# A change to a kernel

A Trainium2 kernel in raw Bass. Each change is traced through the code before it is run; then its result is given, and at the end why.

## The inputs

From the reference program:

~~~python
D_MODEL = 1024
BATCH = 1
SEQ = 512
DEPTH = 2
CHUNK = 64
Q_BLOCK = 128
HEAD_DIM = 64
HEADS_FOX = 6
HEADS_SB = 5
HEADS_DSA = 5
IDX_HEADS = 8
IDX_DIM = 64
DSA_TOPK_MAX = 256
D_FF = 4 * D_MODEL
PLE_DIM = 256
ROPE_THETA = 10000.0
LN_EPS = 1e-5
N_BRANCH = 3
NEG = -1e30
DEEPNORM_ALPHA = (2 * DEPTH) ** 0.25
DEEPNORM_BETA = (8 * DEPTH) ** -0.25
W_FOX = HEADS_FOX * HEAD_DIM
W_SB = HEADS_SB * HEAD_DIM
W_DSA = HEADS_DSA * HEAD_DIM
IN_SPLITS = (W_FOX, W_FOX, W_FOX, HEADS_FOX,
             W_SB, W_SB, W_SB,
             W_DSA, HEAD_DIM, HEAD_DIM,
             IDX_HEADS * IDX_DIM, IDX_DIM, IDX_HEADS,
             N_BRANCH * D_MODEL)
C_IN = sum(IN_SPLITS)
D_NSA = 512
D_LRU = 512
D_CONV = 512
D_MIX = D_NSA + D_LRU + D_CONV
N_HEADS = D_NSA // HEAD_DIM
N_KV = 2
N_REP = N_HEADS // N_KV
KV_W = N_KV * HEAD_DIM
L_CMP = 32
S_CMP = 16
CMP_HIDDEN = 256
L_SLC = 64
K_SEL = 16
WINDOW = 512
LRU_BLOCKS = 8
LRU_BLOCK_W = D_LRU // LRU_BLOCKS
LRU_CONV = 4
def setup_inputs(seed=0):
    out = dict(first_inputs(seed))
    for name, value in second_inputs(seed + 1).items():
        if name != "x":
            out[name + "_2"] = value
    return out
def setup_inputs(seed=0):
    import zlib
    import numpy as np
    out = dict(_drawn_inputs(seed))
    spreads = {}
    factors = {'b_forget': 2.748,
     'norm_g_2': 3.154,
     'b_gate_2': 22.011,
     'cmp_pos_2': 8.0,
     'lru_b_a_2': 25.983,
     'lru_b_i_2': 8.0,
     'conv_dw_b_2': 5.063,
     'conv_ln_g_2': 8.0,
     'conv_ln_b_2': 8.0,
     'final_g_2': 8.051,
     'lru_conv_b_2': 2.795}
    for name, (base, spread) in spreads.items():
        noise = np.random.default_rng([zlib.crc32(name.encode()), seed]).standard_normal(out[name].shape)
        drawn = base * np.exp(spread * noise) if base else spread * noise
        out[name] = __import__('jax').numpy.asarray(drawn.astype(out[name].dtype))
    for name, factor in factors.items():
        out[name] = (out[name] * factor).astype(out[name].dtype)
    return out
~~~

## The kernel

This version passes the check below. Parts that the changes do not touch are left out, as marked.

~~~python
from contextlib import ExitStack
import math
import numpy as np
import concourse.bass as bass
from concourse import mybir
F32 = mybir.dt.float32
F32R = mybir.dt.float32r
BF16 = mybir.dt.bfloat16
I32 = mybir.dt.int32
ALU = mybir.AluOpType
ACT = mybir.ActivationFunctionType
AX = mybir.AxisListType.X
# ... lines 13 to 43 left out
C_QA = 7 * P
C_QB = C_QA + 6
C_KA = C_QB + 6
# ... lines 47 to 54 left out
B_OUTL, B_OUTC, B_OUTN = 48, 52, 56
B_UNITS = 60
B_GROUPS = B_UNITS // SLOTS
# ... lines 58 to 68 left out
def plan(nc, ctx):
    S = Plan()
    S.nc = nc
# ... lines 72 to 76 left out
    S.raw = [at(f"w_raw{s}", [P, W], F32, 4 * s) for s in range(SLOTS)]
    S.wh = [at(f"w_hi{s}", [P, W], F32R, 16 + 4 * s) for s in range(SLOTS)]
    S.wl = [at(f"w_lo{s}", [P, W], F32R, 32 + 4 * s) for s in range(SLOTS)]
    S.xh = at("x_hi", [P, KT * SEQ], F32R, 48)
    S.xl = at("x_lo", [P, KT * SEQ], F32R, 64)
    S.gates = at("gates", [P, 3 * KT * SEQ], F32, 80)
    S.ml = at("merged_lo", [P, KT * SEQ], F32R, 80)
    S.plep = at("ple_proj", [P, KT * SEQ], F32, 80)
    S.qkv = at("proj", [P, A_NPROJ * SEQ], F32, 96)
    S.t = at("ln_in", [P, KT * SEQ], F32, 96)
    S.yacc = at("ffn_sum", [P, KT * SEQ], F32, 96)
    S.praw = at("p_raw", [P, 2 * SEQ], F32, 112)
    S.ph = at("p_hi", [P, 2 * SEQ], F32R, 116)
    S.pl = at("p_lo", [P, 2 * SEQ], F32R, 120)
    S.r = [at(f"idx_relu{e}", [P, SEQ], F32, 96 + 2 * e) for e in range(2)]
    S.sacc = at("idx_sum", [P, 9 * P], F32, 100)
    S.nz = [at(f"neg_abs{e}", [P, n], F32, kb) for e, n, kb in ((0, 3 * P, WK + 16.5), (1, SEQ, 128))]
    S.score = at("idx_score", [P, 9 * P], F32, 140)
    S.dmask = at("sparse_mask", [P, 9 * P], BF16, 144.5)
    S.rh = at("rhs_hi", [P, KT * SEQ], F32R, 130)
    S.rl = at("rhs_lo", [P, KT * SEQ], F32R, 146)
    S.vt = at("v_tok", [P, QB * A_NVT * P], F32, 148)
    S.otok = at("o_tok", [P, QB * D], F32, 162)
    S.mh = at("merged_hi", [P, KT * SEQ], F32R, 162)
    S.cos = at("cos", [P, SEQ], F32, 178)
    S.sin = at("sin", [P, SEQ], F32, 180)
    S.con = at("constants", [P, C_N], F32, 182)
    S.ones = at("ones", [P, P], F32, 185.75)
    S.negones = at("neg_ones", [P, P], F32, 186.25)
    S.idb = at("ident_bf", [P, P], BF16, 186.75)
    S.causb = at("causal_bf", [P, P], BF16, 187)
    S.strictb = at("strict_bf", [P, P], BF16, 187.25)
    S.chunkb = at("chunk_bf", [P, P], BF16, 187.5)
    S.wk = [at(f"work{n}", [P, SEQ], F32, WK + 2 * n) for n in range(8)]
    S.sp = at("softplus_sum", [P, 11 * P], F32, WK + 6)
    S.stk_w = at("stick_weights", [P, 10 * P], F32, WK + 11.5)
    S.c = at("log_f_sum", [P, SEQ], F32, WK + 16)
# ... lines 114 to 117 left out
    S.prmA = small("params_a", DEPTH * PA_N)
    S.cur = small("params_cur", PA_N)
    S.nm = [small(f"neg_max{e}", 1) for e in range(4)]
    S.rs = [small(f"row_sum{e}", 1) for e in range(4)]
    S.rinv = [small(f"row_inv{e}", 1) for e in range(2)]
    S.top = [small(f"top8_{b}", 8) for b in range(3)]
    S.tick = small("tick", 32)
    S.eps = small("ln_eps", 1)
    S.res = at("residual", [P, KT * SEQ], F32, 80)
    S.q = at("b_q", [P, 4 * SEQ], F32, 96)
    S.kv = {n: at(f"b_{n}", [P, SEQ], F32, 104 + 2 * i) for i, n in enumerate(("kc", "ks", "kw", "vc", "vs", "vw", "gl"))}
    S.vbd = at("cmp_values", [P, 2 * 4 * HD], F32, 104)
    S.vtok = {"s": at("b_vs_tok", [P, SEQ], F32, 174.75), "w": at("b_vw_tok", [P, SEQ], F32, 112)}
    S.gate = at("b_gate_tok", [P, QB * 3 * B_HEADS], F32, 116)
    S.cmx, S.csum = (at(f"cmp_{n}", [P, QB * B_HEADS], F32, 116.5 + d) for n, d in (("max", 0), ("sum", 0.25)))
    S.mnh, S.mnl = at("nsa_hi", [P, 4 * SEQ], F32R, 96), at("nsa_lo", [P, 4 * SEQ], F32R, 104)
    S.zl, S.zc, S.zn = (at(f"silu_z_{n}", [P, 4 * SEQ], F32, 118 + 8 * i) for i, n in enumerate(("lru", "conv", "nsa")))
    S.uc = at("glu_out", [P, 4 * UC_W], F32, 142)
    S.ls = at("lru_tanh", [P, 4 * SEQ], F32, 142)
    S.ot2 = at("b_o_tok", [P, QB * 512], F32, 142)
    S.cacc = at("conv_sum", [P, 4 * SEQ], F32, 150.5)
    S.up = at("lru_in", [P, 4 * UP_W], F32, 158.5)
    S.la = at("lru_log_a", [P, 4 * SEQ], F32, 158.5)
    S.xc = at("lru_conv", [P, 4 * SEQ], F32, 166.75)
    S.xch, S.xcl = at("lru_conv_hi", [P, 4 * SEQ], F32R, 142), at("lru_conv_lo", [P, 4 * SEQ], F32R, 158.5)
    S.hkh, S.hkl = (at(f"cmp_hid_k_{n}", [P, 2 * NB2], F32R, 176.75 + d) for n, d in (("hi", 0), ("lo", 0.5)))
    S.kcb = at("cmp_keys", [P, HD], F32, 177.75)
    S.blk = [at(f"cmp_blocks_{n}", [P, 16 * NB2], F32, WK + 4 * i) for i, n in enumerate("kv")]
    S.lri, S.lrt = at("lru_i", [P, 4 * SEQ], F32, 48), at("lru_tmp", [P, 4 * SEQ], F32, 64)
    S.lnsq = [S.kv["vc"], S.kv["vw"]]
    S.hvh, S.hvl = (at(f"cmp_hid_v_{n}", [P, SEQ], F32R, WK + 2 * i) for i, n in ((1, "hi"), (2, "lo")))
    S.pos = at("positions", [P, SEQ], I32, WK + 8)
    S.prmB = at("params_b", [P, SEQ], F32, WK + 16)
    S.cmask = small("cmp_mask", QB * 32)
    S.curB = small("params_b_cur", PB_N)
    S.lam = [small(f"lam{n}", 4) for n in range(5)]
    S.rg = [small(f"gate_inv{e}", 1) for e in range(2)]
    S.eps2, S.halfpi, S.tiny = small("rms_eps", 1), small("half_pi", 1), small("tiny", 1)
    S.ps = [nc.alloc_psum_tensor(f"bank{n}", [P, SEQ], F32) for n in range(8)]
    S.X = S.ps[4:]
# ... lines 158 to 161 left out
    S.raw_landed, S.hi_ready, S.lo_ready = ring("raw_landed"), ring("hi_ready"), ring("lo_ready")
    S.unit_done, S.bank_free = ring("unit_done"), ring("bank_free")
    S.sem = sem
    S.con_landed = sem("con_landed")
    S.x_ready = sem("x_ready")
    S.scaled = sem("scaled")
    S.rot_ready = sem("rot_ready")
    S.rope_done = sem("rope_done")
    S.vt_ready = sem("vt_ready")
    S.vt_done = sem("vt_done")
    S.logf_in = sem("logf_in")
    S.logf_out = sem("logf_out")
    S.idx_ready = sem("idx_ready")
    S.relu_done = sem("relu_done")
    S.idx_acc = sem("idx_acc")
    S.mask_ready = sem("mask_ready")
    S.fox_staged = sem("fox_staged")
    S.fox_aug = sem("fox_aug")
    S.s_staged = sem("s_staged")
    S.d_staged = sem("d_staged")
    S.stk_z = sem("stk_z")
    S.stk_na = sem("stk_na")
    S.stk_ln = sem("stk_ln")
# ... lines 185 to 188 left out
    S.stk_oev = sem("stk_oev")
# ... lines 190 to 192 left out
    S.merge_x = sem("merge_x")
# ... lines 194 to 203 left out
    S.ffn_h = sem("ffn_h")
    S.p_landed = sem("p_landed")
    S.p_ready = sem("p_ready")
    S.y_ready = sem("y_ready")
# ... lines 208 to 259 left out
    S.first_out, S.first_added = sem("first_out"), sem("first_added")
    S.mc_y = sem("mc_y")
    S.mc_hi = sem("mc_hi")
    S.mc_ready = sem("mc_ready")
# ... lines 264 to 294 left out
def pe_unit(S, pe, u, g, out, rh, rl, ready=None, n0=0):
    s = u % SLOTS
    pe.wait_ge(S.lo_ready[s], g + 1)
    pe.wait_ge(S.bank_free[s], g + 1)
# ... lines 299 to 302 left out
    return S.last
def pe_tile(S, s, w, out, rh, rl, k, first, last, lo=0, hi=P):
    nc = S.nc
    wh, wl = (t[s][lo:hi, w * P:(w + 1) * P] for t in (S.wh, S.wl))
    xh, xl = (t[lo:hi, k * SEQ:(k + 1) * SEQ] if isinstance(k, int) else t[lo:hi, bass.ds(k * SEQ, SEQ)] for t in (rh, rl))
    nc.tensor.matmul(out, wh, xh, start=first, stop=False)
    nc.tensor.matmul(out, wh, xl, start=False, stop=False)
    S.last = nc.tensor.matmul(out, wl, xh, start=False, stop=last)
# ... lines 311 to 320 left out
            src = w_dram[bass.ds(g * SLOTS + s, 1), :, :].rearrange("a p n -> (a p) n")
            sp.dma_start(S.raw[s][:, :], src).then_inc(S.raw_landed[s], 16)
def pool_split(S, pool, s, g):
    pool.wait_ge(S.hi_ready[s], g + 1)
    S.nc.gpsimd.tensor_tensor(S.wl[s][:, :], S.raw[s][:, :], S.wh[s][:, :].bitcast(F32), ALU.subtract).then_inc(S.lo_ready[s], 1)
def pool_program(S, pool):
    nc = S.nc
    def splits(n, first):
        with pool.Fori(0, n) as g:
            for s in range(SLOTS):
                pool_split(S, pool, s, first + g)
    splits(DEPTH * A_GROUPS, 0)
    with pool.Fori(0, DEPTH) as L:
        gates = -(-B_BD // SLOTS)
        splits(gates, GB(L, 0))
        pool.wait_ge(S.xc_hi, L + 1)
        nc.gpsimd.tensor_tensor(S.xcl[:, :], S.xc[:, :], S.xch[:, :].bitcast(F32), ALU.subtract).then_inc(S.xc_split, 1)
        last = B_OUTL // SLOTS
        splits(last - gates, GB(L, gates * SLOTS))
        x4h, x4l = S.xh[:, 0:4 * SEQ], S.xl[:, 0:4 * SEQ]
        pool.wait_ge(S.lru_scanned, L + 1)
        nc.gpsimd.tensor_tensor(x4h, S.lrt[:, :], S.zl[:, :], ALU.mult)
# ... lines 343 to 349 stand in the diff
    return (S.X[2], S.ps[2])[n % 2]
def out_of(S, n):
    return (S.X[3], S.ps[3])[n % 2][:, 0:HD]
def attn_pe(S, pe, Z, n0, steps, ident, fill=None):
    nc = S.nc
    N = len(steps)
    def scores(n):
        if n >= 2:
            pe.wait_ge(Z.p, n0 + n - 1)
        for sem, count in steps[n].ready:
            pe.wait_ge(sem, count)
        for i, (lhsT, rhs, c, w) in enumerate(steps[n].qk):
            m = nc.tensor.matmul(S.X[n % 2][:, c:c + w], lhsT, rhs, start=(i == 0), stop=(i == len(steps[n].qk) - 1),
                                 skip_group_check=True)
        m.then_inc(Z.s, 1)
    def turn(n):
        pe.wait_ge(Z.p, n0 + n + 1)
        if n >= 2:
            pe.wait_ge(Z.ptc[n % 2], n0 + n // 2 * 2)
        o = turned(S, n)
        for k in range(steps[n].b + 1):
            m = nc.tensor.transpose(o[:, k * P:(k + 1) * P], S.wk[4 + n % 2][:, k * P:(k + 1) * P], ident)
# ... lines 372 to 444 left out
def fox_steps(S, L, i):
    steps = []
    for e in range(2):
        staged = ((S.fox_staged, L * 14 + i * 4 + 2 * e + 2), (S.fox_aug, L * 7 + i * 2 + e + 1))
        for b in range(QB):
            w = (b + 1) * P
            qk = [(S.wk[e][:, b * P:w], S.wk[2 + e][:, 0:w], 0, w), (S.idb[:, :], S.causb[:, :], b * P, P)]
            def v(k, e=e):
                return cols2(S.vt, k * A_NVT * P + V_FOX + e * HD, i, 2 * HD, HD)
            def norm(n, b=b, e=e):
                S.nc.vector.tensor_scalar(cols2(S.otok, b * D + e * HD, i, 2 * HD, HD), out_of(S, n),
# ... lines 456 to 458 left out
def cols2(t, c0, i, stride, w):
    return t[:, c0 + i * stride:c0 + i * stride + w] if isinstance(i, int) else t[:, bass.ds(i * stride + c0, w)]
def dsa_steps(S, heads):
    steps = []
    for h0, i, q, k in heads:
        for b in range(QB):
# ... lines 465 to 473 left out
            def norm(n, b=b, h0=h0, i=i):
                S.nc.vector.tensor_scalar(cols2(S.otok, b * D + (11 + h0) * HD, i, 2 * HD, HD), out_of(S, n),
# ... lines 476 to 489 left out
def stk_pe(S, pe, n0, h0, heads, fill=None):
# ... lines 491 to 500 left out
    def values(e):
        pe.wait_ge(S.stk_a, n0 + (e + 1) * QB)
        pe.wait_ge(S.stk_oev, h0 + e + 1)
# ... lines 504 to 511 left out
    for m in range(N):
# ... lines 513 to 523 left out
        nc.tensor.matmul(bank[:, 0:w], S.con[:, C_TRI:C_TRI + P], S.sp[:, sp_col(i, e):sp_col(i, e) + w], start=False,
# ... lines 525 to 551 left out
def stk_dve(S, dve, n0, h0, outs, between=None):
    nc = S.nc
    N = len(outs) * QB
    def output(e):
        dve.wait_ge(S.stk_o, h0 + e + 1)
        nc.vector.tensor_copy(outs[e], S.X[2][:, 0:QB * HD].rearrange("p (b d) -> p b d", b=QB)).then_inc(S.stk_oev, 1)
# ... lines 558 to 570 left out
    def softplus(m):
# ... lines 572 to 575 left out
        nc.vector.tensor_tensor(sp[:, 0:P], sp[:, 0:P], S.con[:, C_ST01:C_ST01 + P], ALU.mult).then_inc(S.stk_sp, 1)
# ... lines 577 to 593 left out
def stk_v(S, col, i):
    return lambda kt: cols2(S.vt, kt * A_NVT * P + col, i, 2 * HD, HD)
# ... lines 596 to 610 left out
def ln_act(S, act, n0, t, g, b, between=None):
# ... lines 612 to 619 left out
    for j in range(KT):
        act.wait_ge(S.ln_y, n0 * KT + j + 1)
        for o in (seq(S.xh, j), S.wk[4 + j % 4][:, :]):
# ... lines 623 to 626 left out
def ln_dve(S, dve, n0, t):
# ... lines 628 to 630 left out
    for j in range(KT):
        nc.vector.tensor_tensor(tiles[j], tiles[j], S.X[0][:, :], ALU.subtract).then_inc(S.ln_d, 1)
# ... lines 633 to 635 left out
    for j in range(KT + 2):
        if j < KT:
            nc.vector.tensor_tensor(tiles[j], tiles[j], S.wk[3][:, :], ALU.mult).then_inc(S.ln_y, 1)
        if j >= 2:
            q = j - 2
            dve.wait_ge(S.ln_hi, n0 * KT + q + 1)
            nc.vector.tensor_tensor(seq(S.xl, q), S.wk[4 + q % 4][:, :], seq(S.xh, q).bitcast(F32),
                                    ALU.subtract).then_inc(S.x_ready, 1)
# ... lines 644 to 648 left out
def gate_fill(S, pe, L, i, first, tiles):
    for x in tiles:
# ... lines 651 to 653 left out
        if k == 0:
            pe.wait_ge(S.lo_ready[s], GA(L, u, i) + 1)
            pe.wait_ge(S.bank_free[(u - 2) % SLOTS], GA(L, u - 2, i) + 2)
        pe_tile(S, s, k, S.ps[u % 2][:, :], S.xh, S.xl, k, k == 0, k == KT - 1)
        if k == KT - 1:
            S.last.then_inc(S.unit_done[s], 1)
SC0 = [None, 0, 2 * P, 5 * P]
def a_tensor(S, pe):
    nc = S.nc
    ident = S.con[:, C_ID:C_ID + P]
    with pe.Fori(0, DEPTH) as L:
        G = lambda u, i=0: L * A_GROUPS + u // SLOTS + i
        with pe.Fori(0, 6) as i:
            for u in range(SLOTS):
                pe_unit(S, pe, u, G(u, i), S.ps[u][:, :], S.xh, S.xl,
                        None if u else S.x_ready, L * 2 * KT).then_inc(S.unit_done[u], 1)
        for u in (24, 25):
            pe_unit(S, pe, u, G(u), S.ps[u % SLOTS][:, :], S.xh, S.xl).then_inc(S.unit_done[u % SLOTS], 1)
        pe.wait_ge(S.bank_free[25 % SLOTS], G(25) + 2)
# ... lines 673 to 680 left out
        for n, (u, _, _) in enumerate(ROPE):
            if n >= 2:
                pe.wait_ge(S.rope_done, L * len(ROPE) + n - 1)
            nc.tensor.matmul(S.X[n % 2][:, :], S.con[:, C_ROT:C_ROT + P], S.qkv[:, u * SEQ:(u + 1) * SEQ],
# ... lines 685 to 709 left out
        with pe.Fori(0, 2) as i:
            pe.wait_ge(S.stk_oev, L * 5 + 6)
# ... lines 712 to 723 left out
        with pe.Fori(0, 2) as i:
            pe.wait_ge(S.ot_done, (L + 1) * KT)
            for jj in range(4):
# ... lines 727 to 729 left out
                pe.wait_ge(S.bank_free[s], G(u, i) + 1)
                pe.wait_ge(S.merge_x, L * KT + i * 4 + jj + 1)
# ... lines 732 to 740 left out
                S.last.then_inc(S.unit_done[s], 1)
# ... lines 742 to 747 left out
        for u in (A_OUT + 6, A_OUT + 7):
            pe.wait_ge(S.bank_free[u % SLOTS], G(u) + 2)
        pe.wait_ge(S.bank_free[(A_PLE + 1) % SLOTS], G(A_PLE + 1) + 1)
        for u in (A_PLE, A_PLE + 1):
            s = u % SLOTS
            pe.wait_ge(S.lo_ready[s], G(u) + 1)
            if u == A_PLE:
                pe.wait_ge(S.bank_free[s], G(u) + 1)
            else:
                pe.wait_ge(S.bank_free[(u - 1) % SLOTS], G(u - 1) + 2)
# ... lines 758 to 760 left out
            S.last.then_inc(S.unit_done[s], 1)
        with pe.Fori(0, 4) as q:
            with pe.Fori(0, 2) as i:
                pe.wait_ge(S.bank_free[(A_PLE + 1) % SLOTS], G(A_PLE + 1) + 2)
                for u in range(A_FFN, A_FFN + SLOTS):
                    pe_unit(S, pe, u, G(u, q * 4 + i), S.ps[u % SLOTS][:, :], S.xh, S.xl,
                            None if u > A_FFN else S.x_ready, L * 2 * KT + KT).then_inc(S.unit_done[u % SLOTS], 1)
            with pe.Fori(0, 2) as i:
                for u in range(A_FFN, A_FFN + SLOTS):
                    pe_unit(S, pe, u, G(u, q * 4 + i + 2), S.ps[u % SLOTS][:, :], S.rh, S.rl,
                            None if u > A_FFN else S.ffn_h, (L * 4 + q) * KT + 2).then_inc(S.unit_done[u % SLOTS], 1)
        for i in range(2):
            ln_mean_pe(S, pe, L * 2 + 1, S.y_ready, L * KT + 2, S.yacc, i,
                       lambda j: pe_unit(S, pe, A_PG + j, G(A_PG + j, i), S.ps[(A_PG + j) % SLOTS][:, :], S.xh,
                                         S.xl).then_inc(S.unit_done[(A_PG + j) % SLOTS], 1))
        ln_pe(S, pe, L * 2 + 1)
def a_scalar(S, act, p_dram):
    nc = S.nc
    def take(u, g, out, func, banks=SLOTS):
        s = u % SLOTS
        act.wait_ge(S.unit_done[s], g + 1)
        nc.scalar.activation(out, S.ps[u % banks][:, :], func).then_inc(S.bank_free[s], 1)
# ... lines 783 to 786 left out
    with act.Fori(0, DEPTH) as L:
# ... lines 788 to 815 left out
        def fox_stage(e, i):
            src = S.qkv[64 * e:64 * e + 64, :]
            for t, u in ((e, A_FQ), (2 + e, A_FK)):
                nc.scalar.activation(S.wk[t][0:64, :], cols2(src, u * SEQ, i, SEQ, SEQ), ACT.Copy).then_inc(S.fox_staged, 1)
# ... lines 820 to 833 left out
        with act.Fori(0, 2) as i:
            act.wait_ge(S.stk_oev, L * 5 + i * 2 + 1)
            nc.scalar.activation(S.wk[2][:, :], cols(S.qkv, i + A_SK), ACT.Copy).then_inc(S.s_staged, 1)
            for e in range(2):
                r = slice(64 * e, 64 * e + 64)
                nc.scalar.activation(S.wk[e][r, :], cols2(S.qkv[r, :], A_SQ * SEQ, i, SEQ, SEQ), ACT.Copy).then_inc(S.s_staged, 1)
# ... lines 840 to 842 left out
        with act.Fori(0, 2) as i:
            act.wait_ge(S.stk_oev, L * 5 + 6)
            for e in range(2):
                r = slice(64 * e, 64 * e + 64)
                nc.scalar.activation(S.wk[e][r, :], cols2(S.qkv[r, :], A_DQ * SEQ, i, SEQ, SEQ), ACT.Copy).then_inc(S.d_staged, 1)
# ... lines 848 to 867 left out
        def ple_take(d):
# ... lines 869 to 873 left out
            m.then_inc(S.bank_free[s], 1)
# ... lines 875 to 877 left out
        with act.Fori(0, 4) as q:
            with act.Fori(0, 2) as i:
                for j in range(SLOTS):
# ... lines 881 to 883 left out
                    act.wait_ge(S.ffn_h, (L * 4 + q) * KT + i * SLOTS + j + 1)
                    nc.scalar.activation(S.wk[j % 2][:, :], S.ps[s][:, :], ACT.Relu).then_inc(S.bank_free[s], 1)
# ... lines 886 to 893 left out
        with act.Fori(0, 2) as i:
            for j in range(SLOTS):
# ... lines 896 to 898 left out
                act.wait_ge(S.y_ready, L * KT + i * SLOTS + j + 1)
                nc.scalar.activation(S.wk[4 + j % 2][:, :], S.ps[s][:, :], ACT.Tanh, scale=0.5).then_inc(S.bank_free[s], 1)
# ... lines 901 to 912 left out
def a_vector(S, dve):
    nc = S.nc
    with dve.Fori(0, DEPTH) as L:
# ... lines 916 to 918 left out
        dve.wait_ge(S.bank_free[25 % SLOTS], G(25) + 2)
        for u, n in ((A_FQ, 3), (A_SQ, 2), (A_S4D4Q, 1), (A_DQ, 2)):
            t = S.qkv[:, u * SEQ:(u + n) * SEQ]
            m = nc.vector.tensor_scalar(t, t, HD ** -0.5, None, ALU.mult)
        m.then_inc(S.scaled, 1)
        f, na = S.c[64:128, :], S.wk[5][64:128, :]
        nc.vector.tensor_scalar(f, S.qkv[64:128, A_IKF * SEQ:(A_IKF + 1) * SEQ], S.cur[64:128, PA_BF:PA_BF + 1], None, ALU.add)
        dve.drain()
        nc.vector.scalar_tensor_tensor(out=na, in0=f, scalar=-1.0, in1=f, op0=ALU.mult, op1=ALU.min).then_inc(S.logf_in, 1)
        for n, (u, lo, hi) in enumerate(ROPE):
            t = S.qkv[lo:hi, u * SEQ:(u + 1) * SEQ]
            a, b = S.wk[n % 2][lo:hi, :], S.wk[2 + n % 2][lo:hi, :]
            nc.vector.tensor_tensor(a, t, S.cos[lo:hi, :], ALU.mult)
            dve.wait_ge(S.rot_ready, L * len(ROPE) + n + 1)
            nc.vector.tensor_tensor(b, S.X[n % 2][lo:hi, :], S.sin[lo:hi, :], ALU.mult)
            dve.drain()
            nc.vector.tensor_tensor(t, a, b, ALU.add).then_inc(S.rope_done, 1)
        nc.vector.memset(S.wk[4][64:128, :], 1.0)
        dve.wait_ge(S.logf_out, L + 1)
        nc.vector.scalar_tensor_tensor(out=f, in0=f, scalar=0.0, in1=na, op0=ALU.min, op1=ALU.subtract)
        dve.drain()
        nc.vector.tensor_tensor_scan(na, S.wk[4][64:128, :], f, 0.0, ALU.mult, ALU.add)
        dve.drain()
        nc.vector.tensor_copy(f, na)
# ... lines 943 to 948 stand in the diff
            w = (b + 1) * P
            acc = S.sacc[:, SC0[b]:SC0[b] + w]
            iw = S.vt[:, b * A_NVT * P + V_IW + h:b * A_NVT * P + V_IW + h + 1]
            if h == 0:
                nc.vector.tensor_scalar(acc, S.r[n % 2][:, 0:w], iw, None, ALU.mult).then_inc(S.idx_acc, 1)
            else:
                nc.vector.scalar_tensor_tensor(out=acc, in0=S.r[n % 2][:, 0:w], scalar=iw, in1=acc, op0=ALU.mult,
                                               op1=ALU.add).then_inc(S.idx_acc, 1)
            dve.drain()
        for b in range(1, QB):
# ... lines 959 to 972 stand in the diff
        for e in range(2):
            m = nc.vector.memset(S.wk[e][64 - 64 * e:128 - 64 * e, :], 0.0)
        m.then_inc(S.q0_zero, 1)
        with dve.Fori(0, 2) as i:
            stk_dve(S, dve, (L * 5 + i * 2) * QB, L * 5 + i * 2, [otok_head(S, 6 + e, i) for e in range(2)],
                    lambda m: m % QB in (1, 2) and top_round(S, dve, m % QB - 1))
        nc.vector.tensor_scalar(S.dmask[:, :], S.score[:, :], MARK / 2, NEG, ALU.is_gt, ALU.mult).then_inc(S.mask_ready, 1)
        stk_dve(S, dve, (L * 5 + 4) * QB, L * 5 + 4, [otok_head(S, 10, 0)])
        with dve.Fori(0, 2) as i:
            attn_dve(S, dve, S.dsa, L * 20 + i * 8, dsa_pair(S, i))
        attn_dve(S, dve, S.dsa, L * 20 + 16, dsa_last(S))
        for k in range(KT):
            dve.wait_ge(S.ot_hi, L * KT + k + 1)
            nc.vector.tensor_tensor(S.rl[:, k * SEQ:(k + 1) * SEQ], S.X[k % 4][:, :],
                                    S.rh[:, k * SEQ:(k + 1) * SEQ].bitcast(F32), ALU.subtract).then_inc(S.ot_done, 1)
        with dve.Fori(0, 2) as i:
            for jj in range(4):
                u = A_UP + jj
                s = u % SLOTS
                dve.wait_ge(S.unit_done[s], G(u, i) + 1)
                dve.wait_ge(S.gate_tanh, L * KT + i * 4 + jj + 1)
                a, b, c = S.wk[3 * (jj % 2)][:, :], S.wk[1][:, :], S.wk[2][:, :]
                nc.vector.scalar_tensor_tensor(out=a, in0=cols(S.gates, i * 4 + jj), scalar=1.0, in1=S.ps[s][:, :],
                                               op0=ALU.add, op1=ALU.mult).then_inc(S.bank_free[s], 1)
# ... lines 997 to 999 left out
                m.then_inc(S.merge_x, 1)
# ... lines 1001 to 1008 left out
                nc.vector.scalar_tensor_tensor(out=ml, in0=a, scalar=0.5, in1=mh.bitcast(F32), op0=ALU.mult,
                                               op1=ALU.subtract).then_inc(S.merge_done, 1)
# ... lines 1011 to 1013 left out
        nc.vector.tensor_tensor(S.pl[:, :], S.praw[:, :], S.ph[:, :].bitcast(F32), ALU.subtract).then_inc(S.p_ready, 1)
        with dve.Fori(0, 2) as i:
            for j in range(SLOTS):
# ... lines 1017 to 1020 left out
                nc.vector.scalar_tensor_tensor(out=t, in0=cols(S.xh, i * SLOTS + j).bitcast(F32), scalar=ALPHA,
                                               in1=S.ps[s][:, :], op0=ALU.mult, op1=ALU.add).then_inc(S.bank_free[s], 1)
                dve.drain()
                nc.vector.scalar_tensor_tensor(out=t, in0=cols(S.xl, i * SLOTS + j).bitcast(F32), scalar=ALPHA,
# ... lines 1025 to 1027 left out
        nc.vector.tensor_scalar(S.yacc[:, :], S.xh[:, :].bitcast(F32), ALPHA, None, ALU.mult)
        dve.drain()
        nc.vector.scalar_tensor_tensor(out=S.yacc[:, :], in0=S.xl[:, :].bitcast(F32), scalar=ALPHA, in1=S.yacc[:, :],
                                       op0=ALU.mult, op1=ALU.add)
        with dve.Fori(0, 4) as q:
            with dve.Fori(0, 2) as i:
                for j in range(SLOTS):
# ... lines 1035 to 1038 left out
                    nc.vector.tensor_tensor(cols(S.rl, i * SLOTS + j), h, cols(S.rh, i * SLOTS + j).bitcast(F32),
                                            ALU.subtract).then_inc(S.ffn_h, 1)
            with dve.Fori(0, 2) as i:
                for j in range(SLOTS):
# ... lines 1043 to 1046 left out
                    nc.vector.tensor_tensor(y, y, S.ps[s][:, :], ALU.add).then_inc(S.bank_free[s], 1)
        with dve.Fori(0, 2) as i:
            for j in range(SLOTS):
                u = A_PG + j
                s = u % SLOTS
                dve.wait_ge(S.bank_free[s], G(u, i) + 2)
# ... lines 1053 to 1056 left out
                nc.vector.scalar_tensor_tensor(out=y, in0=a, scalar=0.5, in1=y, op0=ALU.mult,
                                               op1=ALU.add).then_inc(S.y_ready, 1)
        ln_dve(S, dve, L * 2 + 1, S.yacc)
def GB(L, u, i=0):
    return DEPTH * A_GROUPS + L * B_GROUPS + u // SLOTS + i
def seq(t, j):
    return t[:, j * SEQ:(j + 1) * SEQ]
# ... lines 1064 to 1075 left out
def rms_act(S, act, n0):
    rms_root(S, act, n0)
    for j in range(KT):
        act.wait_ge(S.rms_y, n0 * KT + j + 1)
        S.nc.scalar.activation(seq(S.xh, j), S.wk[4 + j % 4][:, :], ACT.Copy).then_inc(S.rms_hi, 1)
def rms_dve(S, dve, n0):
# ... lines 1082 to 1085 left out
    for j in range(KT + 2):
# ... lines 1087 to 1089 left out
        if j >= 2:
            q = j - 2
            dve.wait_ge(S.rms_hi, n0 * KT + q + 1)
            nc.vector.tensor_tensor(seq(S.xl, q), S.wk[4 + q % 4][:, :], seq(S.xh, q).bitcast(F32),
                                    ALU.subtract).then_inc(S.x_ready, 1)
            dve.drain()
def partner(S, u):
    s = u % SLOTS
    return S.ps[s - 2] if u < B_OUTL else S.X[(0, 2, 3, 0)[s]]
def pairs_pe(S, pe, L, u, rh, rl, k0, ready=None, n0=0):
    s = u % SLOTS
    pe.wait_ge(S.lo_ready[s], GB(L, u) + 1)
    pe.wait_ge(S.bank_free[s], GB(L, u) + 1)
    if u == B_OUTN + 3:
        pe.wait_ge(S.bank_free[0], GB(L, B_OUTN) + 2)
# ... lines 1105 to 1109 left out
    S.last.then_inc(S.unit_done[s], 1)
def nsa_steps(S, L, i):
    steps = []
    for tt in range(2):
        staged = ((S.q_staged, L * 10 + i * 4 + 2 * tt + 2),)
        for src, k, br in (("s", S.kv["ks"], 1), ("w", S.kv["kw"], 2)):
            for e in range(2):
                for b in range(QB):
# ... lines 1118 to 1122 left out
                    def scale(n, b=b, e=e, br=br, tt=tt):
                        gate = cols2(S.gate, b * 3 * B_HEADS + e * 12 + tt * 3 + br, i, 6, 1)
                        S.nc.vector.tensor_scalar(S.rg[n % 2][:, :], S.rinv[n % 2][:, :], gate, None, ALU.mult)
                    def norm(n, b=b, e=e, tt=tt):
                        o = cols2(S.ot2, b * 512 + e * 256 + tt * HD, i, 2 * HD, HD)
# ... lines 1128 to 1131 left out
def out_fill(S, pe, L, i, n):
    j, k = divmod(n, KT)
    o, kk = divmod(k, 4)
    g = GB(L, B_OUTL, i)
    if k == 0:
        pe.wait_ge(S.lo_ready[j], g + 1)
        pe.wait_ge(S.first_added, L * 8 + i * 4 + j + 1)
    if k == 4:
        pe.wait_ge(S.bank_free[(j - 1) % SLOTS], g + 2 if j else g + 1)
    pe_tile(S, j, k, S.ps[o][:, :], S.xh, S.xl, i * 4 + kk, kk == 0, kk == 3)
    if k == 3:
        S.last.then_inc(S.first_out, 1)
    if k == KT - 1:
        S.last.then_inc(S.unit_done[j], 1)
def out_add(S, dve, L, i, j, o):
    if o == 0:
        dve.wait_ge(S.first_out, L * 8 + i * 4 + j + 1)
    else:
        dve.wait_ge(S.unit_done[j], GB(L, B_OUTL, i) + 1)
    r = seq(S.res, 2 * j + o)
    S.nc.vector.tensor_tensor(r, r, S.ps[o][:, :], ALU.add).then_inc(S.bank_free[j] if o else S.first_added, 1)
# ... lines 1153 to 1156 left out
def b_tensor(S, pe):
    nc = S.nc
    ident = S.con[:, C_ID:C_ID + P]
    for j in range(KT):
        rms_pe(S, pe, 0, j)
    with pe.Fori(0, DEPTH) as L:
        with pe.Fori(0, 5) as i:
            for u in range(SLOTS):
                pe_unit(S, pe, u, GB(L, u, i), S.ps[u][:, :], S.xh, S.xl, None if u else S.x_ready,
                        KT * (1 + 2 * DEPTH) + L * KT).then_inc(S.unit_done[u], 1)
        for u in range(20, B_ZL):
            pe_unit(S, pe, u, GB(L, u), S.ps[u % SLOTS][:, :], S.xh, S.xl).then_inc(S.unit_done[u % SLOTS], 1)
        for x in range(12):
            if x == 0:
                pe.wait_ge(S.bank_free[B_G % SLOTS], GB(L, B_G) + 2)
# ... lines 1172 to 1178 left out
            if x == ROPE_AT:
                pe.wait_ge(S.bank_free[(B_Q + 3) % SLOTS], GB(L, B_Q + 3) + 2)
            for n in range(max(0, 2 * (x - ROPE_AT)), max(0, min(NROPE, 2 * (x - ROPE_AT) + 2))):
                if n >= 2:
                    pe.wait_ge(S.b_rope_done, L * NROPE + n - 1)
                nc.tensor.matmul(S.X[n % 2][:, :], S.con[:, C_ROT:C_ROT + P], rope_tiles(S)[n], start=True,
# ... lines 1185 to 1192 left out
            pe_unit(S, pe, u, GB(L, u), S.ps[u % SLOTS][:, :], S.xh, S.xl).then_inc(S.unit_done[u % SLOTS], 1)
        s = B_BD % SLOTS
        for u in range(B_BD - SLOTS, B_BD):
            pe.wait_ge(S.bank_free[u % SLOTS], GB(L, u) + 2)
        pe.wait_ge(S.lo_ready[s], GB(L, B_BD) + 1)
        pe.wait_ge(S.xc_split, L + 1)
        for t in range(4):
# ... lines 1200 to 1203 left out
            S.last.then_inc(S.lru_ready if t < 3 else S.unit_done[s], 1)
        pe.wait_ge(S.b_rope_done, (L + 1) * NROPE)
        for kv in range(2):
            pe.wait_ge(S.blk_ready, L * 2 + kv + 1)
            for q in range(4):
# ... lines 1209 to 1215 left out
                pe.wait_ge(S.lo_ready[s], GB(L, u) + 1)
                for k in range(4):
# ... lines 1218 to 1220 left out
                    bh, bl = (t[:, c:c + NB2] for t in (S.xh, S.xl))
# ... lines 1222 to 1236 left out
        pe.wait_ge(S.lo_ready[s], GB(L, B_CMP2) + 1)
# ... lines 1238 to 1248 left out
        pe.wait_ge(S.lo_ready[s], GB(L, B_CMP2 + 1) + 1)
# ... lines 1250 to 1260 left out
            for t in range(B_REP):
                o = S.X[b // 2][:, (b % 2) * 256:(b % 2 + 1) * 256].rearrange("p (g t n) -> p g t n", g=2, t=B_REP)[:, :, t, :]
                mm = nc.tensor.matmul(o, S.q[:, t * SEQ + b * P:t * SEQ + (b + 1) * P],
                                      S.kcb[:, :].rearrange("p (g n) -> p g n", g=2), start=True, stop=True, skip_group_check=True)
            if b % 2:
                mm.then_inc(S.cs_ready, 1)
        for u in (B_PW2, B_PW2 + 1):
            pairs_pe(S, pe, L, u, S.xh, S.xl, 4, S.un_ready, L * 4)
        pe.wait_ge(S.vbd_ready, L + 1)
        for h in range(2):
            pe.wait_ge(S.cp_ready, L * 2 + h + 1)
            for k in range(4):
                mm = nc.tensor.transpose(S.X[2 + h][:, k * P:(k + 1) * P], S.wk[4 + h][:, k * P:(k + 1) * P], ident)
            mm.then_inc(S.cpt_ready, 1)
        for b in range(QB):
            pe.wait_ge(S.cpt_copied, L * 2 + b // 2 + 1)
            if b >= 2:
                pe.wait_ge(S.oc_done, L * 4 + b - 1)
            for g in range(2):
                c = ((b % 2) * 2 + g) * P
                mm = nc.tensor.matmul(S.X[b % 2][:, g * 256:(g + 1) * 256], S.wk[6 + b // 2][:, c:c + P],
                                      S.vbd[:, g * 256:(g + 1) * 256], start=True, stop=True, skip_group_check=True)
            mm.then_inc(S.oc_ready, 1)
# ... lines 1284 to 1290 stand in the diff
        pe.wait_ge(S.nsa.out, (L + 1) * 64 + 2)
        for k in range(4):
            for b in range(QB):
                mm = nc.tensor.transpose(S.X[k][:, b * P:(b + 1) * P], S.ot2[:, b * 512 + k * P:b * 512 + (k + 1) * P], ident)
            mm.then_inc(S.bt_ready, 1)
        for j in range(4):
            pairs_pe(S, pe, L, B_OUTN + j, S.mnh, S.mnl, 0, None if j else S.mn_ready, L * 4)
            for x in range(2 * j - 2, 2 * j):
                if x >= 0:
                    rms_pe(S, pe, L + 1, x)
        rms_pe(S, pe, L + 1, KT - 2)
        rms_pe(S, pe, L + 1, KT - 1)
def b_scalar(S, act, T):
    nc = S.nc
    def take(L, u, i, out, func, **kw):
        s = u % SLOTS
        act.wait_ge(S.unit_done[s], GB(L, u, i) + 1)
        nc.scalar.activation(out, S.ps[s][:, :], func, **kw).then_inc(S.bank_free[s], 1)
        act_split(S, act, u, GB(L, u, i))
    def used(L, u, i=0):
        act.wait_ge(S.unit_done[u % SLOTS], GB(L, u, i) + 1)
        act_split(S, act, u, GB(L, u, i))
    act.dma_start(S.prmB[:, :], T["prm_b"]).then_inc(S.pb_landed, 16)
    for j in range(KT):
        rms_square(S, act, 0, j)
    with act.Fori(0, DEPTH) as L:
# ... lines 1317 to 1348 left out
        for x in range(12):
            z = (S.zl, S.zc, S.zn)[x // 4]
# ... lines 1351 to 1362 left out
        for t in range(4):
            if t < 3:
                act.wait_ge(S.lru_ready, L * 3 + t + 1)
            else:
                act.wait_ge(S.unit_done[B_BD % SLOTS], GB(L, B_BD) + 1)
# ... lines 1368 to 1380 left out
        def hidden(kv):
            act.wait_ge(S.unit_done[(B_CMP1 + 3) % SLOTS], GB(L, B_CMP1 + 4 * kv + 3) + 1)
# ... lines 1383 to 1395 left out
        for t in range(4):
# ... lines 1397 to 1399 left out
            nc.scalar.activation(seq(S.xh, 4 + t), seq(S.cacc, t), ACT.Copy).then_inc(S.cl_hi, 1)
# ... lines 1401 to 1413 left out
        def nsa_after(n, i):
# ... lines 1415 to 1418 left out
            if n and n % KT == 0:
                used(L, B_OUTL + n // KT - 1, i)
# ... lines 1421 to 1423 left out
        for t in range(4):
            act.wait_ge(S.mc_y, L * 4 + t + 1)
            nc.scalar.activation(seq(S.xh, 4 + t), seq(S.zc, t), ACT.Copy).then_inc(S.mc_hi, 1)
        with act.Fori(0, 2) as i:
            attn_act(S, act, S.nsa, L * 64 + i * 32, nsa_steps(S, L, i),
                     lambda n: nsa_after(n, i))
            used(L, B_OUTL + 3, i)
# ... lines 1431 to 1438 left out
def free_bank(S, dve, u):
    s = u % SLOTS
    S.nc.vector.memset(S.tick[:, 24 + s:25 + s], 0.0).then_inc(S.bank_free[s], 1)
def b_rope_tables(S, dve, L):
# ... lines 1443 to 1453 left out
    nc.vector.tensor_scalar(k, k, magic, None, ALU.subtract)
# ... lines 1455 to 1486 left out
def b_vector(S, dve):
# ... lines 1488 to 1491 left out
    for j in range(KT):
        nc.vector.tensor_tensor(seq(S.res, j), seq(S.xh, j).bitcast(F32), seq(S.xl, j).bitcast(F32),
                                ALU.add).then_inc(S.res_ready, 1)
    dve.wait_ge(S.pb_landed, 16)
    with dve.Fori(0, DEPTH) as L:
# ... lines 1497 to 1508 left out
        for j in range(4):
            u = B_GB + j
            dve.wait_ge(S.bank_free[u % SLOTS], GB(L, u) + 2)
            t = S.uc[:, j * UC_W + CONV_K - 1:(j + 1) * UC_W]
            stt(out=t, in0=S.wk[6 + j % 2][:, :], scalar=1.0, in1=t, op0=ALU.add, op1=ALU.mult).then_inc(S.glu_done, 1)
        for k in range(LRU_K):
            for t in range(4):
                src, o, w = S.up[:, t * UP_W + k:t * UP_W + k + SEQ], seq(S.xc, t), col(PB_LCW + t * LRU_K + k)
                if k == 0:
                    dve.wait_ge(S.bank_free[t], GB(L, B_U + t) + 2)
# ... lines 1519 to 1548 left out
        dve.wait_ge(S.unit_done[(B_BD - 1) % SLOTS], GB(L, B_BD - 1) + 1)
        for kv in range(2):
# ... lines 1551 to 1554 left out
            bh, bl = S.xh[:, c:c + 16 * NB2], S.xl[:, c:c + 16 * NB2]
# ... lines 1556 to 1559 left out
            nc.vector.tensor_tensor(bl, S.blk[kv][:, :], bh.bitcast(F32), ALU.subtract).then_inc(S.blk_ready, 1)
# ... lines 1561 to 1569 left out
        def split_hidden(kv):
# ... lines 1571 to 1574 left out
            if kv == 0:
# ... lines 1576 to 1578 left out
                nc.vector.tensor_tensor(hl, h, hh.bitcast(F32), ALU.subtract).then_inc(S.hid_split, 1)
            else:
# ... lines 1581 to 1588 left out
                for i in range(4):
                    m = nc.vector.tensor_tensor(rep(S.hvl, i), one(i), rep(S.hvh, i).bitcast(F32), ALU.subtract)
# ... lines 1591 to 1608 left out
        dve.wait_ge(S.unit_done[B_CMP2 % SLOTS], GB(L, B_CMP2) + 1)
# ... lines 1610 to 1617 left out
        dve.wait_ge(S.unit_done[(B_CMP2 + 1) % SLOTS], GB(L, B_CMP2 + 1) + 1)
# ... lines 1619 to 1625 left out
        for h in range(2):
# ... lines 1627 to 1637 left out
            nc.vector.tensor_tensor(p3, p3, mx.unsqueeze(2).to_broadcast([P, 16, 32]), ALU.subtract).then_inc(S.cexp_in, 1)
        for t in range(4):
            dve.wait_ge(S.cl_hi, L * 4 + t + 1)
            nc.vector.tensor_tensor(seq(S.xl, 4 + t), seq(S.cacc, t), seq(S.xh, 4 + t).bitcast(F32), ALU.subtract).then_inc(S.un_ready, 1)
# ... lines 1642 to 1644 left out
            sm = S.csum[:, 16 * h:16 * h + 16]
            nc.vector.tensor_reduce(sm, p3, AX, ALU.add)
            dve.drain()
            nc.vector.tensor_scalar(sm, sm, 1e-30, None, ALU.max)
            dve.drain()
            nc.vector.reciprocal(sm, sm)
            dve.drain()
            gate = S.gate[:, 48 * h:48 * h + 48].rearrange("p (r c) -> p r c", c=3)[:, :, 0]
            nc.vector.tensor_tensor(sm, sm, gate, ALU.mult)
            dve.drain()
            nc.vector.tensor_tensor(p3, p3, sm.unsqueeze(2).to_broadcast([P, 16, 32]), ALU.mult).then_inc(S.cp_ready, 1)
        for n in range(4):
            e = 1 - n % 2
            m = nc.vector.memset(S.wk[n][64 * e:64 * e + 64, :], 0.0)
        m.then_inc(S.q_zero, 1)
        for b in range(QB):
            dve.wait_ge(S.oc_ready, L * 4 + b + 1)
            nc.vector.tensor_copy(S.ot2[:, b * 512:(b + 1) * 512], S.X[b % 2][:, :]).then_inc(S.oc_done, 1)
        for d in range(2):
            u = B_PW2 + d
            s = u % SLOTS
            dve.wait_ge(S.unit_done[s], GB(L, u) + 1)
            nc.vector.tensor_tensor(seq(S.zc, 2 * d), seq(S.zc, 2 * d), S.ps[s][:, :], ALU.mult).then_inc(S.mc_y, 1)
# ... lines 1668 to 1676 stand in the diff
            out_add(S, dve, L, i, 3, 1)
            dve.drain()
        for k in range(4):
            dve.wait_ge(S.bt_ready, L * 4 + k + 1)
            nc.vector.tensor_tensor(seq(S.zn, k), seq(S.zn, k), S.X[k][:, :], ALU.mult).then_inc(S.mn_y, 1)
        for k in range(4):
            dve.wait_ge(S.mn_hi, L * 4 + k + 1)
            nc.vector.tensor_tensor(seq(S.mnl, k), seq(S.zn, k), seq(S.mnh, k).bitcast(F32), ALU.subtract).then_inc(S.mn_ready, 1)
        for j in range(4):
            s = (B_OUTN + j) % SLOTS
            dve.wait_ge(S.unit_done[s], GB(L, B_OUTN + j) + 1)
            nc.vector.tensor_tensor(seq(S.res, 2 * j), seq(S.res, 2 * j), S.ps[s][:, :], ALU.add).then_inc(S.res_ready, 1)
            nc.vector.tensor_tensor(seq(S.res, 2 * j + 1), seq(S.res, 2 * j + 1), partner(S, B_OUTN + j)[:, :],
                                    ALU.add).then_inc(S.res_ready, 1)
            free_bank(S, dve, B_OUTN + j)
    dve.wait_ge(S.rms_std, DEPTH + 1)
    nc.vector.reciprocal(S.wk[3][:, :], S.wk[2][:, :])
    dve.drain()
    for j in range(KT):
        stt(out=seq(S.res, j), in0=seq(S.res, j), scalar=S.prmB[:, PB_FINAL + j:PB_FINAL + j + 1], in1=S.wk[3][:, :],
            op0=ALU.mult, op1=ALU.mult).then_inc(S.y_done, 1)
def prime(S, dve, sems):
    for n, sm in enumerate([sm for sm, times in sems for _ in range(times)]):
        S.nc.vector.memset(S.tick[:, n:n + 1], 0.0).then_inc(sm, 1)
def setup_sync(S, sp, T):
    for dst, src in ((S.con, T["con"]), (S.cos, T["cos"]), (S.sin, T["sin"]), (S.prmA, T["prm_a"]), (S.t, T["x"]), (S.cmask, T["cmask"])):
# ... lines 1703 to 1709 stand in the diff
    nc.vector.memset(S.eps[:, :], LN_EPS)
    nc.vector.memset(S.eps2[:, :], RMS_EPS)
    nc.vector.memset(S.halfpi[:, :], math.pi / 2)
    nc.vector.memset(S.tiny[:, :], 1e-30)
    dve.wait_ge(S.con_landed, 16 * 6)
    for dst, c in ((S.idb, C_ID), (S.causb, C_CAUS), (S.strictb, C_STRICT), (S.chunkb, C_CHUNK)):
        nc.vector.tensor_copy(dst[:, :], S.con[:, c:c + P])
    nc.vector.tensor_copy(S.xh[:, :], S.t[:, :])
    dve.drain()
    for k in range(KT):
        nc.vector.tensor_tensor(S.xl[:, k * SEQ:(k + 1) * SEQ], S.t[:, k * SEQ:(k + 1) * SEQ],
                                S.xh[:, k * SEQ:(k + 1) * SEQ].bitcast(F32), ALU.subtract).then_inc(S.x_ready, 1)
def program(nc, T, out):
    with ExitStack() as ctx:
        S = plan(nc, ctx)
        groups = T["w"].shape[0] // SLOTS
        block = ctx.enter_context(nc.Block())
        @block.sync
        def _(sp):
            setup_sync(S, sp, T)
            sp_stream(S, sp, T["w"], groups)
            for j in range(KT):
# ... lines 1732 to 1775 left out
def units_b(a, l):
# ... lines 1777 to 1779 left out
    q, kc, vc, ks, vs, kw, vw, gl, zn, ul, zl, ga, gb, zc = (w[:, at[n]:at[n + 1]] for n in range(14))
    q = q.reshape(D, 2, B_REP, HD).transpose(0, 2, 1, 3).reshape(D, 512)
    gl = np.concatenate([gl, np.zeros((D, P - 24), w.dtype)], axis=1)
    plain = units_of(np.concatenate([ga, gb, ul, kc, ks, kw, vc, vs, vw, gl, q, zl, zc, zn], axis=1))
# ... lines 1784 to 1824 left out
def constants():
# ... lines 1826 to 1835 left out
    for h in range(6):
        c[96 + h, C_QA + h] = 1.0
        c[64 + h, C_QB + h] = 1.0
# ... lines 1839 to 1846 left out
def arrays_of(a):
# ... lines 1848 to 1856 left out
    return {
        "x": feature_major(np.asarray(a["x"])[0]),
        "p": np.stack([feature_major(np.asarray(a["p"])[l, 0]) for l in range(DEPTH)]),
        "w": np.stack(units), "con": constants(), "cos": cos, "sin": sin, "prm_a": prm.reshape(P, -1),
# ... lines 1861 to 1873 left out
~~~

## The check

Each version is built for the chip and then run in the instruction-level simulator with its race detector on. The run must end, and the outputs must be finite and agree with the reference within bounds. A version can fail by a data race, a semaphore race, a deadlock, NaN or inf, wrong values, a read of memory that it has not written, or a refusal by the build. The simulator fills memory that was never written with NaN and refuses most reads of bytes that still belong to an earlier tile.

## Change 1, to the kernel above

~~~diff
--- before.py
+++ after.py
@@ -343,7 +343,11 @@
         nc.gpsimd.tensor_tensor(S.la[:, :], S.lrt[:, :], S.zl[:, :], ALU.mult)
         pool.drain()
         nc.gpsimd.tensor_tensor(x4l, S.la[:, :], x4h.bitcast(F32), ALU.subtract).then_inc(S.lru_done, 1)
-        splits(B_GROUPS - last, GB(L, B_OUTL))
+        splits(1, GB(L, B_OUTL))
+        for t in range(4):
+            pool.wait_ge(S.mc_hi, L * 4 + t + 1)
+            nc.gpsimd.tensor_tensor(seq(S.xl, 4 + t), seq(S.zc, t), seq(S.xh, 4 + t).bitcast(F32), ALU.subtract).then_inc(S.mc_ready, 1)
+        splits(B_GROUPS - last - 1, GB(L, B_OUTC))
     for s in range(SLOTS):
         pool_split(S, pool, s, DEPTH * (A_GROUPS + B_GROUPS))
 def turned(S, n):
@@ -943,6 +947,10 @@
         for e in range(2):
             nc.vector.tensor_scalar(S.wk[2 + e][64:128, :], na, S.con[64:128, C_KA:C_KA + 1], S.con[64:128, C_KB:C_KB + 1],
                                     ALU.mult, ALU.add)
+        def fox_rows(e, i):
+            qa, qb = cols2(S.con[64:128, :], C_QA + e, i, 2, 1), cols2(S.con[64:128, :], C_QB + e, i, 2, 1)
+            nc.vector.tensor_scalar(S.wk[e][64:128, :], f, qa, qb, ALU.mult, ALU.add).then_inc(S.fox_aug, 1)
+        fox_rows(0, 0)
         dve.wait_ge(S.vt_done, (L + 1) * A_NVT)
         for n, (b, h) in enumerate(idx_steps()):
             dve.wait_ge(S.relu_done, L * 24 + n + 1)
@@ -959,14 +967,10 @@
             nc.vector.memset(S.sacc[0:64, SC0[b] + b * P + 64:SC0[b] + (b + 1) * P], NEG)
         dve.drain()
         nc.vector.tensor_copy(S.score[:, :], S.sacc[:, :])
-        def fox_rows(e, i):
-            qa, qb = cols2(S.con[64:128, :], C_QA + e, i, 2, 1), cols2(S.con[64:128, :], C_QB + e, i, 2, 1)
-            nc.vector.tensor_scalar(S.wk[e][64:128, :], f, qa, qb, ALU.mult, ALU.add).then_inc(S.fox_aug, 1)
         def fox_after(n, i):
             if n == 4:
                 fox_rows(0, i + 1)
             top_round(S, dve, n % 2)
-        fox_rows(0, 0)
         with dve.Fori(0, 3) as i:
             fox_rows(1, i)
             attn_dve(S, dve, S.fox, (L * 3 + i) * 8, fox_steps(S, L, i), lambda n: fox_after(n, i))
@@ -1284,7 +1288,8 @@
         with pe.Fori(0, 2) as i:
             pe.wait_ge(S.lru_done, L + 1)
             pe.wait_ge(S.oc_done, L * 4 + 4)
-            pe.wait_ge(S.mc_ready, L * 4 + 4)
+            pe.wait_ge(S.mc_y, L * 4 + 4)
+            pe.wait_ge(S.mc_ready, L * 4 + i * 4 + 1)
             pe.wait_ge(S.q_zero, L + 1)
             attn_pe(S, pe, S.nsa, L * 64 + i * 32, nsa_steps(S, L, i), ident,
                     lambda n, half: half and out_fill(S, pe, L, i, n))
@@ -1668,9 +1673,6 @@
             nc.vector.tensor_tensor(seq(S.zc, 2 * d + 1), seq(S.zc, 2 * d + 1), partner(S, u)[:, :], ALU.mult).then_inc(S.mc_y, 1)
             dve.drain()
             free_bank(S, dve, u)
-        for t in range(4):
-            dve.wait_ge(S.mc_hi, L * 4 + t + 1)
-            nc.vector.tensor_tensor(seq(S.xl, 4 + t), seq(S.zc, t), seq(S.xh, 4 + t).bitcast(F32), ALU.subtract).then_inc(S.mc_ready, 1)
         with dve.Fori(0, 2) as i:
             attn_dve(S, dve, S.nsa, L * 64 + i * 32, nsa_steps(S, L, i),
                      lambda n: n and n % 4 == 0 and out_add(S, dve, L, i, *divmod(n // 4 - 1, 2)))
@@ -1703,7 +1705,7 @@
         sp.dma_start(dst[:, :], src).then_inc(S.con_landed, 16)
 def setup_vector(S, dve):
     nc = S.nc
-    prime(S, dve, [(b, 1) for b in S.bank_free] + [(S.stk_oev, 1), (S.first_added, 1), (S.merge_x, 2), (S.ffn_h, 2), (S.y_ready, 2),
+    prime(S, dve, [(b, 1) for b in S.bank_free] + [(S.stk_oev, 1), (S.first_added, 1), (S.mc_ready, 1), (S.merge_x, 2), (S.ffn_h, 2), (S.y_ready, 2),
                                                    (S.fox.out, 2), (S.dsa.out, 2), (S.nsa.out, 2)])
     nc.vector.memset(S.ones[:, :], 1.0 / D)
     nc.vector.memset(S.negones[:, :], -1.0)
~~~

### Trace

1. Hunks in order.
 - Pool: `splits(B_GROUPS - last, ...)` becomes one group, four subtracts into `S.xl` tiles 4..7 (reading `S.zc` and `S.xh`, waiting `mc_hi`, incrementing `mc_ready`), then the remaining groups.
 - `a_vector`: `fox_rows` and its first call move above the index loop. They write `S.wk[0][64:128]`, read `f` = `S.c[64:128]` and increment `fox_aug`.
 - The old definition and call are removed.
 - PE: waits `mc_y` at `L*4 + 4` and `mc_ready` at `L*4 + i*4 + 1`.
 - `b_vector`: the four DVE subtracts go.
 - `prime`: `mc_ready` gets one increment.

2. Pool group count. `last = B_OUTL // SLOTS` = 48/4 = 12 and `B_GROUPS` = 60/4 = 15. Before: groups 12, 13, 14. After: `splits(1, GB(L, 48))` gives 12, and `splits(2, GB(L, 52))` gives 13 and 14. The sets agree.

3. Does PE start a fill too early? The fill reads tile `i * 4 + kk`: trip i=0 uses tiles 0..3, covered by `lru_done`; trip i=1 uses 4..7. With the prime, L=0 waits 1 then 5, and L=1 waits 5 then 9. Value 5 means the prime plus all four subtracts of layer 0; 9 means all eight. The i=0 waits are met by older increments, so only i=1 gates, and it gates the tiles it reads.

4. Can Pool overwrite `xl` tiles 4..7 while `pairs_pe` for `B_PW2 + 1` still reads them? `mc_hi` follows ACT's write of `xh` tile 4+t, the very tile that those matmuls read as well. In `pe_tile` the last matmul of a tile reads `xh` after the one reading `xl`, and the Trainium skill's TensorE page says that matmuls complete in program order. Any order protecting `xh` therefore protects `xl`. ACT's own wait for that may lie in lines 1421-1423, which are left out; the printed text shows no change there.

5. The removed DVE waits also held back PE's reuse of PSUM. The readers of `S.ps[s]` and `partner(S, u)` each increment `mc_y`, four per layer, so `pe.wait_ge(S.mc_y, L * 4 + 4)` covers all four reads. `zc` reaches Pool through `mc_y`, ACT and `mc_hi`.

6. Is there a cycle? Pool needs group 12 split, then `mc_hi`. PE at i=0 needs group 12 only, and at i=1 needs `mc_ready`. Group 13 is split after the subtracts, and ACT reaches `nsa_after` after its `mc_hi` loop. No loop of waits appears. All Pool operands are SBUF, so its lack of a PSUM port does not matter.

7. Prime columns: 4 + 1 + 1 + 1 + six pairs (12) = 19, columns 0..18 of `tick`, below column 24 that `free_bank` uses.

8. The moved `fox_rows(0, 0)`. Its destination `wk[0][64:128]` was last used in the rope loop by DVE, with drains since. Whether index staging uses those rows lies in lines 685-709 and 788-815, which are left out. What of the source `f`? The printed sequence is `nc.vector.tensor_scan`-style scan into `na`, `dve.drain()`, `nc.vector.tensor_copy(f, na)`, then the `for e` loop of two `tensor_scalar` into `wk[2]` and `wk[3]` reading `na`, then `fox_rows(0, 0)` reading `f`. The hunk's numbering puts `for e` at 943, directly after the copy, so no unseen line sits between.

9. Correction of wording in step 8: the scan line is `nc.vector.tensor_tensor_scan(na, ...)`. Is the write of `f` closed before the read? The two operations between read `na` and write `wk[2]`, `wk[3]`; neither drains nor waits. The next wait, `vt_done`, comes after the new call. Before the change, the index loop's `dve.drain()` stood between copy and read.

10. The Trainium skill's VectorE page says that a same-engine read after write is not made safe by queue order, though one intervening operation removed the stale read in its measurements. So two intervening operations may give right numbers on silicon, but that is an observation of timing, not an order. The code elsewhere places `dve.drain()` between such pairs, as right after the scan. A detector that goes by declared ordering finds none here.

11. `fox_aug` counts stay seven per layer in the same order: first `(0,0)`, then `(1,i)` and `(0,i+1)`. PE's counts still match.

12. Weighing: the `mc_ready` move holds together. The copy into `f` and the read in the early `fox_rows(0, 0)` are unordered on every run, in layer 0 already. The forecast is a data race on `S.c[64:128]`; the remaining doubt is whether the detector accepts the two operations between as enough.

Verdict before the run: it fails with a data race (chance of passing: 14 in 100).

### Result

The version failed with a data race.

~~~text
RaceCondition: Single-core race (core 0)
READ(log_f_sum_103) without proper synchronization with prior op WRITE(log_f_sum_103) which is DVE instruction #79, but this READ is only synchronized with DVE instructions through #78.
Prior Instruction I-6872 : DVE TensorCopy out=[dt.float32@log_f_sum_103_set+32768:[[512, 64], [1, 512]]] in=[dt.float32@work5_98_set+32768:[[512, 64], [1, 512]]] 
Current Instruction I-6875 : DVE TensorScalarPtr out=[dt.float32@work0_93_set+32768:[[512, 64], [1, 512]]] in=[dt.float32@log_f_sum_103_set+32768:[[512, 64], [1, 512]], dt.float32@constants_86_set+59136:[[910, 64], [1, 1]], dt.float32@constants_86_set+59142:[[910, 64], [1, 1]]] op0=AluOpType.mult reverse0=False op1=AluOpType.add reverse1=False apply_transpose=False is_tensor_scalar_addr=False is_scalar_tensor_tensor=False is_tensor_tensor_scan=False negate_second_output=False  update:S[fox_aug]++1
~~~

## Trying a fix

Steps 9 and 10 found it: DVE #79, I-6872, is the copy into `f`; I-6875 is the early `fox_rows(0, 0)`, synchronized only through #78. A drain directly before that call supplies the missing completion and keeps the move. The moved Pool subtracts show no such slip.

~~~diff
--- before.py
+++ after.py
@@ -951,4 +951,5 @@
             qa, qb = cols2(S.con[64:128, :], C_QA + e, i, 2, 1), cols2(S.con[64:128, :], C_QB + e, i, 2, 1)
             nc.vector.tensor_scalar(S.wk[e][64:128, :], f, qa, qb, ALU.mult, ALU.add).then_inc(S.fox_aug, 1)
+        dve.drain()
         fox_rows(0, 0)
         dve.wait_ge(S.vt_done, (L + 1) * A_NVT)
~~~

The drain completes the copy into `f` before `fox_rows(0, 0)` reads it, on both layers. It adds no semaphore count and no space, and can close no cycle of waits. The `mc_ready` waits hold by the trace. The remaining doubt is a second fault, hidden so far: a left-out index step that still uses `wk[0][64:128]`, which the early call now writes. A pass is likelier. Chance of passing: 77 in 100.

The patched version passed the check.

The pass confirms that the drain orders the copy into `f` before the early read, and no further fault showed. The patched version was not run on a chip. The drain cures the fault and keeps both moves. It also makes the early call wait for the two `tensor_scalar` into `S.wk[2 + e]`. A drain directly after `nc.vector.tensor_copy(f, na)` would also serve, untested.

## Why change 1 failed

The rule that decides the case is in the message: a DVE read of bytes that an earlier DVE instruction wrote needs synchronization, and queue order is none. The Trainium skill's VectorE page also says that the per-op pipeline flush does not make such a read safe. Before the change, the index loop's `dve.drain()` calls stood between the two.

On a chip harm is unlikely: that page measured one intervening DVE op as enough to remove the stale read, and two stand here. That is a measurement, not a guarantee, and this pair was not run on a chip.

The trace in hindsight. The forecast was right, and steps 8 to 10 decided it. Step 8's misnamed scan was corrected in step 9. The recounts in steps 3, 7 and 11 hold: `mc_ready` waits of 1, 5 and 5, 9, then 19 primed increments, then seven `fox_aug` per layer.

Steps 4 and 8 left ACT's order before writing `xh`, and the use of `wk[0]` rows in the index part, to left-out lines. The patched version keeps both moves, so the check accepts them. The doubt in step 12, whether two intervening operations satisfy the detector, is settled: they do not.

To carry over. When a DVE instruction is moved earlier, list the waits and drains it moved ahead of, and check that between each DVE write whose bytes it reads and the read itself there is still a drain, or a wait that is met only once that write has completed. Intervening DVE instructions do not count as order for this checker.
